# A change to a kernel

A Trainium2 kernel in Tile. Each change is traced through the code before it is run; then its result is given, and at the end why.

## The inputs

From the reference program:

~~~python
D_MODEL = 1024
BATCH = 1
SEQ = 1024
DEPTH = 2
GRID_W = 64
CTX_LEN = 256
N_FOURIER_GROUPS = 4
FOURIER_GROUP_DIM = D_MODEL // 8
FOURIER_WIDTH = N_FOURIER_GROUPS * FOURIER_GROUP_DIM
N_SGU_HEADS = 4
SGU_HEAD_DIM = D_MODEL // 8
SGU_WIDTH = N_SGU_HEADS * SGU_HEAD_DIM
CHUNK = 128
EVEN_IN_WIDTH = FOURIER_WIDTH + 2 * SGU_WIDTH
EVEN_OUT_WIDTH = FOURIER_WIDTH + SGU_WIDTH
NA_HEADS = 16
NA_HEAD_DIM = D_MODEL // NA_HEADS
WIN_H = 8
WIN_W = 16
D_FF = 2816
CONV_W = 3
N_MOD = 6
EPS = 1e-6
NEG_INF = -1e30
N_EVEN = (DEPTH + 1) // 2
N_ODD = DEPTH // 2
kernel_name = "hybrid_fourier_sgu_natten_dit"
_drawn_inputs = setup_inputs
def setup_inputs(seed: int = 0) -> dict:
    key = jax.random.key(seed)
    ks = jax.random.split(key, 24)
    nrm = jax.random.normal
    D = D_MODEL
    return {
        "x": nrm(ks[0], (BATCH, SEQ, D), jnp.float32),
        "c": nrm(ks[1], (BATCH, D), jnp.float32),
        "ctx": nrm(ks[2], (BATCH, CTX_LEN, D), jnp.float32),
        "c_ctx": nrm(ks[3], (D,), jnp.float32),
        "norm1_g": 1.0 + 0.1 * nrm(ks[4], (DEPTH, D), jnp.float32),
        "norm2_g": 1.0 + 0.1 * nrm(ks[5], (DEPTH, D), jnp.float32),
        "ada_w": 0.5 * D ** -0.5 * nrm(ks[6], (DEPTH, D, N_MOD * D), jnp.float32),
        "ada_b": 0.02 * nrm(ks[7], (DEPTH, N_MOD * D), jnp.float32),
        "even_w_in": D ** -0.5 * nrm(ks[8], (N_EVEN, D, EVEN_IN_WIDTH), jnp.float32),
        "even_w_s": CHUNK ** -0.5 * nrm(ks[9], (N_EVEN, N_SGU_HEADS, CHUNK, CHUNK), jnp.float32),
        "even_b_s": 1.0 + 0.1 * nrm(ks[10], (N_EVEN, N_SGU_HEADS, CHUNK), jnp.float32),
        "even_w_out": EVEN_OUT_WIDTH ** -0.5 * nrm(ks[11], (N_EVEN, EVEN_OUT_WIDTH, D), jnp.float32),
        "odd_w_qkv": D ** -0.5 * nrm(ks[12], (N_ODD, D, 3 * D), jnp.float32),
        "odd_q_g": 1.0 + 0.1 * nrm(ks[13], (N_ODD, NA_HEAD_DIM), jnp.float32),
        "odd_k_g": 1.0 + 0.1 * nrm(ks[14], (N_ODD, NA_HEAD_DIM), jnp.float32),
        "odd_rpb": 0.1 * nrm(ks[15], (N_ODD, NA_HEADS, 2 * WIN_H - 1, 2 * WIN_W - 1), jnp.float32),
        "odd_w_o": D ** -0.5 * nrm(ks[16], (N_ODD, D, D), jnp.float32),
        "ffn_w_up": D ** -0.5 * nrm(ks[17], (DEPTH, D, 2 * D_FF), jnp.float32),
        "ffn_conv_w": CONV_W ** -0.5 * nrm(ks[18], (DEPTH, CONV_W, D_FF), jnp.float32),
        "ffn_conv_b": 0.02 * nrm(ks[19], (DEPTH, D_FF), jnp.float32),
        "ffn_w_down": D_FF ** -0.5 * nrm(ks[20], (DEPTH, D_FF, D), jnp.float32),
    }
def setup_inputs(seed=0):
    import zlib
    import numpy as np
    out = dict(_drawn_inputs(seed))
    spreads = {}
    factors = {'ctx': 2.769,
     'even_b_s': 3.456,
     'odd_q_g': 8.0,
     'odd_k_g': 8.0,
     'odd_rpb': 29.066,
     'ffn_conv_b': 8.0}
    for name, (base, spread) in spreads.items():
        noise = np.random.default_rng([zlib.crc32(name.encode()), seed]).standard_normal(out[name].shape)
        drawn = base * np.exp(spread * noise) if base else spread * noise
        out[name] = __import__('jax').numpy.asarray(drawn.astype(out[name].dtype))
    for name, factor in factors.items():
        out[name] = (out[name] * factor).astype(out[name].dtype)
    return out
~~~

## The kernel

This version passes the check below. Parts that the changes do not touch are left out, as marked.

~~~python
import math
from contextlib import ExitStack
import concourse.bass as bass
import concourse.tile as tile
from concourse import mybir
from concourse.masks import make_identity
from concourse._compat import with_exitstack
F32 = mybir.dt.float32
F32R = mybir.dt.float32r
AF = mybir.ActivationFunctionType
ALU = mybir.AluOpType
PSUM = bass.MemoryType.PSUM
P = 128
D = 1024
KD = D // P
NL = 1024
NCX = 256
NMOD = 6
DFF = 2816
NF = DFF // P
# ... lines 21 to 25 left out
ROWS = 16
CB = 8
PASSES = ((0, 0), (0, 1), (1, 0))
def f32(ap):
    return ap.bitcast(F32)
class Half:
    def __init__(self, n, step, fresh, span, live, kept):
        self.n, self.step, self.fresh, self.span, self.live, self.kept = n, step, fresh, span, live, kept
HALVES = ((Half(256, 256, [(0, 0, 512, 0)], [(0, 0, 512, 0)], [(0, 0, 510, 0)], (508,)),
           Half(258, 258, [(0, 512, 512, 4)], [(0, 508, 516, 0)], [(0, 510, 514, 2)], (0,))),
          (Half(320, 324, [(0, 0, 512, 0), (1, 0, 128, 512)], [(0, 0, 512, 0), (1, 0, 128, 512)],
                [(0, 0, 510, 0), (1, 0, 126, 512)], (508, 636)),
           Half(324, 324, [(0, 512, 512, 4), (1, 128, 128, 520)], [(0, 508, 516, 0), (1, 124, 132, 516)],
                [(0, 510, 514, 2), (1, 126, 130, 518)], (0, 516))))
WIDTH = (4 * 258, 4 * 324)
# ... lines 41 to 47 stand in the diff
        return self.acc[:, NL:NL + NCX] if b == 2 else self.acc[:, b * 512:(b + 1) * 512]
    def add(self, k, b, x):
        self.n += 1
        self.lasts[b] = self.tmp[self.n % 2][:, :x.shape[1]]
        self.net.sq_add(k, self.cols(b), x, self.lasts[b])
    def get(self, b):
        return self.cols(b), self.lasts[b]
class Ffn:
# ... lines 56 to 70 stand in the diff
        self.w2 = net.width // 2
        self.acts, self.wds, self.raw, self.slots, self.hf = {}, {}, {}, {}, {}
# ... lines 73 to 83 stand in the diff
        lo = i // 14 * h.step
        return self.slabs[i % 14][:, lo:lo + h.n]
    def first_weights(self):
# ... lines 87 to 93 stand in the diff
        for j, a in enumerate(self.hfa):
            self.hf[j], self.hf[j + 4] = a[:, 0], a[:, 1]
        self.hf[3] = self.t([P, self.w2], "g", bufs=1)
        self.hf[7] = self.t([P, 8 * P], "wq", bufs=3)[:, :self.w2]
        for names in (("A00", "S2"), ("S1", "S4")):
            t = self.net.t(self.net.wpool, [P, 2, KD, P], "wh", F32R, bufs=2)
            for i, x in enumerate(names):
                self.slots[x] = t[:, :, 4 * i:4 * i + 4]
    def scaled(self, s, i, k, o, r):
        nc, net = self.nc, self.net
        st, lo, n, c = self.halves[s].fresh[i]
        sh, gs = net.mod[:, self.layer, st, 3, :], net.gs[:, self.layer, 1, st, :]
        nc.vector.scalar_tensor_tensor(o, self.xs[st][k][:, lo:lo + n], gs[:, k:k + 1], r, ALU.mult, ALU.mult)
        nc.scalar.activation(o, o, AF.Identity, bias=sh[:, k:k + 1])
    def first_norm(self, i):
        st, lo, n, c = self.halves[0].fresh[i]
        for k in range(KD):
# ... lines 111 to 169 stand in the diff
        op = nc.gpsimd.tensor_tensor
        raw = {}
        def load(i):
            t = net.t(net.wpool, [P, KD, P], "wr", bufs=2)
            lo = i * DFF + f * P
            nc.sync.dma_start(t, up[:, lo:lo + P].rearrange("(k p) n -> p k n", p=P))
            raw[f"A{i}0"], raw[f"A{i}1"] = t[:, 0:4], t[:, 4:8]
# ... lines 177 to 185 stand in the diff
                raw["S3"], raw["S2"] = raw["A10"], x
# ... lines 187 to 193 stand in the diff
        raw = self.t([P, 2, 512], "wrd")
        f, lo = j // 2 * 2, j % 2 * 512
# ... lines 196 to 214 stand in the diff
            self.soon = self.up_weights(1, self.slots)
            self.soon["load0"]()
# ... lines 217 to 352 stand in the diff
        self.uid = 0
    def nm(self, s):
        self.uid += 1
        return f"{s}_{self.uid}"
    def t(self, pool, shape, tag, dtype=F32, bufs=None):
        if bufs is None:
            bufs = self.psbufs.get(tag)
        kw = {} if bufs is None else {"bufs": bufs}
        return pool.tile(shape, dtype, tag=tag, name=self.nm(tag), **kw)
    def split(self, h, l, src, e=None):
        self.nc.scalar.activation(h, src, AF.Copy)
        return (e or self.nc.vector).tensor_tensor(l, src, f32(h), ALU.subtract)
    def raw_weights(self, src, tag="wr"):
        raw = self.t(self.wpool, [P, KD, P], tag, bufs=2)
        self.nc.sync.dma_start(raw, src.rearrange("(k p) n -> p k n", p=P))
        return raw
    def weights(self, src, raw=None, e=None):
        raw = self.raw_weights(src) if raw is None else raw
# ... lines 371 to 373 left out
    def proj(self, items, srcs, order=range(KD), by_block=False, hooks=None, apart=False):
        nc = self.nc
        order = list(order)
        hooks = hooks or {}
        if by_block:
            for i, s in enumerate(srcs):
                some = [(w, outs[i:i + 1]) for w, outs in items if len(outs) > i]
# ... lines 381 to 392 left out
    def mm3(self, out, l, r, first=True, last=True):
# ... lines 394 to 428 left out
        self.mod = self.t(cp, [P, 2, 2, NMOD, KD], "mod")
        self.gs = self.t(cp, [P, 2, 2, 2, KD], "gs")
        def early():
            c = k1()
            nc.scalar.activation(self.sT[:, :, 0], c[:, 0:8], AF.Silu)
            nc.scalar.activation(self.sT[:, :, 1], c[:, 8:16], AF.Silu)
            self.n1g, self.n2g, self.convb = c[:, 16:32], c[:, 32:48], c[:, 48:92]
            self.adab = k2()
# ... lines 437 to 455 left out
        acc = self.t(self.ps, [P, 512], "pq")
# ... lines 457 to 472 left out
        bias = self.adab[:, layer * 48 + j * 8:layer * 48 + j * 8 + 8].rearrange("p (q b) -> p q b", b=2)
# ... lines 474 to 487 left out
        acc = room()
# ... lines 489 to 523 left out
    def sq_add(self, k, acc, x, tmp):
        nc = self.nc
        nc.scalar.activation(acc if k == 0 else tmp, x, AF.Square)
        if 0 < k < KD - 1:
            nc.gpsimd.tensor_tensor(acc, acc, tmp, ALU.add)
    def presum(self, acc):
        pre = self.t(self.cpool, [P, 8], "pre", bufs=3)[:, :acc.shape[1] // P]
        self.nc.vector.tensor_copy(pre, self.colsum(acc))
        return pre
    def rstd_col(self, pre, last):
        nc = self.nc
        n = last.shape[1] // P
        col = self.t(self.cpool, [P, 8], "rcol", bufs=3)[:, :n]
        nc.vector.tensor_tensor(col, self.colsum(last), pre, ALU.add)
        nc.scalar.activation(col, col, AF.Sqrt, bias=self.eps)
        nc.vector.reciprocal(col, col)
        return col
    def roots(self, x):
        self.nc.scalar.activation(self.junk, x, AF.Sqrt, bias=self.eps, scale=0.0)
    def spread_to(self, out, col):
        for i in range(0, col.shape[1], 4):
            n = min(4, col.shape[1] - i)
# ... lines 546 to 552 stand in the diff
            for e, w, outs in mats:
                self.proj([(w, [outs[b]])], [srcs[b]], order, hooks=queue.pop(0) if queue else None)
                with self.tc.high_priority():
                    update(e, b, outs[b])
                    square(e, b)
            def sums(b=b):
                with self.tc.high_priority():
                    a, last = acc(b)
                    cols[b] = self.rstd_col(self.presum(a), last)
            def rest(b=b):
                with self.tc.high_priority():
# ... lines 564 to 575 stand in the diff
    def norm_block(self, xs, r, hs, layer, n, s, scratch):
        nc = self.nc
        sh = self.mod[:, layer, s, 0 if n == 0 else 3, :]
        gs = self.gs[:, layer, n, s, :]
        w = r.shape[1]
        ts = {}
        def scaled(k):
            ts[k] = scratch()[:, :w]
            nc.vector.scalar_tensor_tensor(ts[k], xs[k], gs[:, k:k + 1], r, ALU.mult, ALU.mult)
        ahead = 1
        for k in range(KD + ahead):
            if k < KD:
                scaled(k)
                nc.scalar.activation(hs[k][0], ts[k], AF.Identity, bias=sh[:, k:k + 1])
            if k >= ahead:
                j = k - ahead
                nc.vector.scalar_tensor_tensor(hs[j][1], ts[j], sh[:, j:j + 1], f32(hs[j][0]), ALU.add, ALU.subtract)
    def blocks(self, xl, xc, h):
        res = []
        for st, x, lo, n, c, ho in ((0, xl, 0, 512, 0, self.lat), (0, xl, 512, 512, 512, self.lat + 512),
                                    (1, xc, 0, NCX, NL, 0)):
            if x is not None:
                res.append((slice(c, c + n), st, [t[:, lo:lo + n] for t in x],
                            h and [[p[:, ho:ho + n] for p in hk] for hk in h]))
        return res
    def operand(self, i):
        tag, bufs = ("hs", 14) if i < 7 else ("hx", 2)
# ... lines 603 to 607 left out
    def srcs(self, h, ctx):
        cols = [slice(self.lat + lo, self.lat + lo + 512) for lo in (0, 512)] + [slice(0, NCX)] * ctx
        return [lambda k, p, c=c: h[k][p][:, c] for c in cols]
    def even(self, h, ada, spill, ws, hooks, close):
# ... lines 612 to 615 left out
        def go(*cols, ws=None, hooks=None, fill=0):
            hooks = hooks or {}
# ... lines 618 to 634 left out
        first = go(8, 9, ws=ws, hooks=hooks)
# ... lines 636 to 783 left out
        for (f, L, ps, tb, ar, ac, mid, _), es, e in zip(streams, eo, em):
# ... lines 785 to 800 left out
        for (f, L, ps, tb, ar, ac, _, end), st, ms in zip(streams, sts, mss):
# ... lines 802 to 825 left out
        sp = self.t(pool, [P, 2, n], f"hsp{n}", F32R, bufs=1)
# ... lines 827 to 839 left out
    def cols(self, ap):
        return ap.rearrange("p (r cb c) -> p cb r c", cb=CB, c=8)
# ... lines 842 to 894 left out
        todo = []
# ... lines 896 to 945 left out
        self.bias = {}
# ... lines 947 to 959 left out
        raw = self.t(self.att0, [P, ROWS, 3, 8], "braw")
# ... lines 961 to 974 left out
        for lo, n, k0, m in ((896, 2, 1, mr), (0, 3, 0, mi), (640, 2, 0, mr)):
# ... lines 976 to 978 left out
    def attention(self, pool, first, xl):
        nc = self.nc
        self.att1 = pool
        tiles, st, ph, sums = {0: first}, {}, {}, {}
        oo, of, todo, wide, scaled, done, first_scores = [], [], [], [], [], [], []
# ... lines 984 to 1037 left out
        def high(hd, cb):
            tl, v = st[hd, cb]
            nc.scalar.activation(v[:, 0], tl, AF.Copy)
        def low(hd, cb):
            tl, v = st.pop((hd, cb))
            nc.vector.tensor_tensor(v[:, 1], tl, f32(v[:, 0]), ALU.subtract)
# ... lines 1044 to 1099 left out
        def scale(steady=False):
# ... lines 1101 to 1109 left out
        def split(steady=False):
            pr, j = done.pop()
            o, h, l = (chunk(t[:, 0:NL], j) for t in (of[pr], oo[pr][0], oo[pr][1]))
            if steady:
                nc.gpsimd.tensor_copy(h, o)
            else:
                nc.scalar.activation(h, o, AF.Copy)
            nc.gpsimd.tensor_tensor(l, o, f32(h), ALU.subtract)
        order = (('S0', 0), ('w1', 3), ('H0', 1), ('L1', 4), ('R0', 0), ('F0', 2), ('T1', 1), ('E0', 1), ('F1', 2), ('A1', 4), ('T0', 0), ('c0', 2), ('S1', 0), ('X1', 2), ('V1', 3), ('M0', 0), ('w0', 2), ('c1', 2), ('E1', 1), ('Y1', 2))
# ... lines 1119 to 1122 left out
        engines = mybir.EngineType
        proj = []
        sums[0] = self.t(pool, [P, CB, 2], "sums", bufs=2)
# ... lines 1126 to 1133 left out
        with self.tc.manual_schedule(engines={engines.PE, engines.DVE, engines.Activation}):
            for i in range(n + max(lag for _, lag in order)):
# ... lines 1136 to 1153 left out
                if i == n - 12:
                    raw = self.raw_weights(self.a["odd_w_o"][0][:, 0:P], "wh")
# ... lines 1156 to 1163 left out
            while done or todo or wide:
                if done:
                    split()
                    continue
                if not wide:
                    widen()
                spread(self.t(self.ps, [P, NL], "st"))
                scale()
                split()
            project(KD - 1)
            nc.vector.scalar_tensor_tensor(xl[0], proj[1], self.mod[:, 1, 0, 2, 0:1], xl[0], ALU.mult, ALU.add)
        return oo
    def run(self, out):
        nc, tc, a = self.nc, self.tc, self.a
        dr = tc.dram_tile
        xd = dr([KD, P, NL + NCX], F32, name="xd")
# ... lines 1180 to 1186 stand in the diff
        self.psbufs = {"ps": 2, "pq": 4}
        self.cpool = self.ctx.enter_context(pool(name="cpool", bufs=1))
        self.wpool = self.ctx.enter_context(pool(name="wpool", bufs=2))
        with tc.using_default_side("right"):
            self.xpool = self.ctx.enter_context(pool(name="xpool", bufs=8))
# ... lines 1192 to 1195 left out
        self.hpool = cstack.enter_context(pool(name="hpool0", bufs=1))
        self.width, self.lat = WIDTH[1], NCX
# ... lines 1198 to 1202 left out
        with pool(name="psa", bufs=2, space=PSUM) as self.ps:
            xl, xc = [self.xl() for _ in range(KD)], [self.xc() for _ in range(KD)]
            sstack = ExitStack()
            sp = sstack.enter_context(pool(name="start", bufs=1))
            early, late = self.setup(mp)
# ... lines 1208 to 1214 left out
            acc = self.t(sp, [P, T], "acc")
            h = [self.operand(i) for i in range(KD)]
            blks = self.blocks(xl, xc, h)
            def turn(i, k):
                n = len(xn[i])
                pt = self.t(self.ps, [P, 512], "pq")
                for j in range(n):
                    nc.tensor.transpose(pt[:, j * P:(j + 1) * P], xn[i][j][:, k * P:(k + 1) * P], self.ident)
                if i == 0:
                    nc.vector.tensor_copy(blks[i][2][k], pt[:, :n * P])
                else:
                    nc.scalar.activation(blks[i][2][k], pt[:, :n * P], AF.Copy)
# ... lines 1227 to 1238 left out
            def room():
                return self.t(mp, [P, 512], "adaw", bufs=6)
# ... lines 1241 to 1297 left out
            xl, xc, items = [], [], []
            fstack = ExitStack()
            hooks = {1: lambda: next(work), 4: lambda: (next(work), operand(3, f[3]))}
            for d in range(KD):
                x1, x2 = self.xl(), self.xc()
# ... lines 1303 to 1313 left out
                def update(e, i, out):
                    c, st, xs, _ = blks[i]
                    nc.vector.scalar_tensor_tensor(xs[e], out, self.mod[:, 0, st, 2, e:e + 1], xs[e],
                                                   ALU.mult, ALU.add)
                if d == KD - 1:
# ... lines 1319 to 1323 left out
                    hooks = self.finish(items, self.srcs(y, True), order, update, ffn, sq.get,
                                        lambda e, i: sq.add(e, i, blks[i][2][e]))
                    break
                self.proj([it[1:] for it in items], self.srcs(y, True), order=order, hooks=hooks)
                if d == 0:
                    fp = fstack.enter_context(pool(name="ffn0", bufs=1))
                    more = rest(chunks[6:], lambda: self.t(fp, [P, D], "wd", bufs=4))
                    hooks = {i: lambda: next(more, None) for i in range(KD)}
                    ffn = Ffn(self, 0, (xl, xc), [t for k in order[:7] for t in y[k]], fp)
                    sq = ffn.sq
                for e, w, outs in items:
                    for i in range(3):
                        update(e, i, outs[i])
                        sq.add(e, i, blks[i][2][e])
                items = []
        self.psbufs = {"pq": 8}
        with pool(name="psb", bufs=2, space=PSUM) as self.ps:
            h = [[ffn.slabs[2 * k + q] for q in range(2)] for k in range(KD - 1)]
            wide, cols = [], []
# ... lines 1343 to 1351 stand in the diff
                cols.append(self.rstd_col(self.presum(acc), tmp))
            def early():
                h.append(self.operand(KD - 1))
                r = self.t(fp, [P, 4, P], "ws", bufs=1).rearrange("p k n -> p (k n)")
                self.spread_to(r, cols[0])
                yield
                with tc.issue_after(ffn.tail.ins):
# ... lines 1359 to 1365 stand in the diff
                o, c = room(d, b), 0
                for x, t0, n in late[0][b]:
                    nc.scalar.activation(o[:, c:c + n], x[d][:, t0:t0 + n], AF.Square)
                    c += n
                if 0 < d < KD - 1:
                    nc.gpsimd.tensor_tensor(room(0, b), room(0, b), o, ALU.add)
            def room(d, b):
                n = 384 + 128 * b
                if d == 0 or (d == KD - 1 and b == 0):
                    lo = 384 * b if d == 0 else 896
                    return wide[0][:, lo:lo + n]
                return wide[1][:, d % 2 * 648:d % 2 * 648 + n]
            def sums(b):
                cols.append(self.rstd_col(self.presum(room(0, b)), room(KD - 1, b)))
            def norm(b):
                self.spread_to(room(0, b), cols[b + 1])
                for x, st, t0, n, c in late[1][b]:
# ... lines 1383 to 1396 left out
            first = []
# ... lines 1398 to 1404 left out
        self.hpool = self.ctx.enter_context(pool(name="hpool1", bufs=1))
        self.width, self.lat = WIDTH[0], 0
# ... lines 1407 to 1410 left out
        with pool(name="psd", bufs=2, space=PSUM, reuse_waits="tile") as self.ps, pool(name="ffn1", bufs=1) as fp:
            ffn = Ffn(self, 1, (xl,), [t for k in range(KD - 1) for t in o[k]], fp)
            sq = ffn.sq
            blks = self.blocks(xl, None, None)
            def update(e, i, out):
                xs = blks[i][2]
                nc.vector.scalar_tensor_tensor(xs[e], out, self.mod[:, 1, 0, 2, e:e + 1], xs[e], ALU.mult, ALU.add)
# ... lines 1418 to 1453 left out
            def early():
                for d in range(KD):
                    emit(d, 0, 384)
                    yield
            def done(d, b):
                if d > 0:
                    emit(d - 1, *((384, 256), (640, 384))[b])
                if d == KD - 1:
                    emit(d, *((384, 256), (640, 384))[b])
# ... lines 1463 to 1511 left out
    outs = []
# ... lines 1513 to 1519 left out
~~~

## The check

Each version is built for the chip and then run in the instruction-level simulator with its race detector on. The run must end, and the outputs must be finite and agree with the reference within bounds. A version can fail by a data race, a semaphore race, a deadlock, NaN or inf, wrong values, a read of memory that it has not written, or a refusal by the build. The simulator fills memory that was never written with NaN and refuses most reads of bytes that still belong to an earlier tile. Tile gives a tile its slot at its first write; tiles of one tag take their slots in the order in which the code first writes them, while other ready work may be reordered; a deadlock over slots is found when the kernel is built.

## Change 1, to the kernel above

~~~diff
--- before.py
+++ after.py
@@ -41,7 +41,7 @@
 class Squares:
     def __init__(self, net, pool):
         self.net, self.lasts, self.n = net, {}, 0
-        self.acc = f32(net.t(pool, [P, 2, net.width // 2], "act", F32R, bufs=4)).rearrange("p a b -> p (a b)")
+        self.acc = net.t(pool, [P, net.width], "sq", bufs=1)
         t = net.t(pool, [P, D], "wrd")
         self.tmp = t[:, 0:512], t[:, 512:1024]
     def cols(self, b):
@@ -56,15 +56,19 @@
     OPS = ("B00", "B10", "B11", "T1", "T2", "T3", "N4")
     PROD = dict(P1=("A00", "B00"), P2=("A01", "B10"), P3=("S4", "B11"), P4=("A11", "N4"), P5=("S1", "T1"),
                 P6=("S2", "T2"), P7=("S3", "T3"))
-    ORDER = ("P1", "P2", "P6", "P5", "P7", "P4", "P3")
-    FEED = dict(P2=("A00",), P6=("A01",), P5=("S2",), P7=("S1", "load0"), P4=("S3", "A11", "load1"), P3=("S4", "s"))
-    AFTER = dict(P5=1, P4=1, P3=2)
-    AFTER2 = dict(P4=1, P3=3)
-    ORDER0 = ("P1", "P2", "P3", "P5", "P6", "P7", "P4")
-    FEED0 = dict(P1=("A00",), P2=("A01",), P5=("S1",), P6=("S2", "load0"), P7=("S3",), P4=("A11", "load1", "S4", "s"))
-    FEED1 = dict(P6=("A00", "A01"), P5=("S2",), P7=("S1", "load0"), P4=("S3", "A11", "load1"), P3=("S4", "s"))
-    BESIDE = {1: (1, 3, 6), 2: (1, 2, 4, 5, 6), 3: (1, 2, 4, 5, 6)}
-    POOL = ("A00", "A01", "A11")
+    STEADY = ("P1", "X2-", "prep", "P2", "c00", "silu-", "mul-", "hA00", "P6", "acth-", "c00+", "actl-", "P5", "U", "hA01",
+              "lA00", "X3-", "P7", "hS1", "lS1", "D0", "V", "c11+", "lA01", "P4", "hS2", "hS3", "X0", "lS2", "D1", "c10",
+              "lS3", "load0", "hA11", "P3", "lA11", "load1", "X1", "N", "D2", "hS4", "c01+", "gate", "lS4", "taps", "D3", "s")
+    START = ("P1", "first", "hA00", "lA00", "oT1", "P2", "c00", "hA01", "lA01", "c00+", "P3", "oT2", "sums", "P1+", "oT3",
+             "hS1", "lS1", "c00++", "P2+", "c00p+", "P5", "oN4", "hS2", "lS2", "prep", "P6", "U", "load0", "c01+", "P7", "V",
+             "c11+", "hS3", "lS3", "c01p5", "P4", "c10", "hA11", "lA11", "gate", "load1", "hS4", "taps", "lS4", "s")
+    SECOND = ("P6", "silu-", "hA00", "U", "mul-", "P5", "acth-", "hA01", "lA00", "actl-", "P7", "hS1", "lS1", "V", "c11+",
+              "lA01", "prep", "P4", "hS2", "hS3", "lS2", "c10", "lS3", "load0", "hA11", "P3", "lA11", "load1", "hS4",
+              "c01+", "gate", "lS4", "taps", "s")
+    FREED = dict(P1="B00", P2="B10", P6="T2", P5="T1", P7="T3", P4="N4", P3="B11")
+    TURN = ("O0", "oB10", "silu-", "mul-", "w0", "O1", "acth-", "actl-", "w1", "oT2", "M04", "M05", "M14", "Y4", "M06",
+            "M15", "Y5", "oT1", "M07", "M16", "Y6", "M17", "D0", "Y7", "oT3", "X0", "D1", "D2", "X1", "oN4", "D3")
+    KEPT = ("B00", "B10", "B11", "T3", "T1", "N4", "T2")
     def __init__(self, net, layer, xs, slabs, pool):
         self.net, self.nc, self.layer, self.xs, self.slabs, self.pool = net, net.nc, layer, xs, slabs, pool
         self.halves = HALVES[len(xs) - 1]
@@ -73,11 +77,12 @@
         self.halo = net.t(pool, [P, KD, 2, 4], "halo")
         self.nd = net.nd[len(xs) - 1]
         self.hfa = [f32(self.act()) for _ in range(3)]
+        self.rx = self.t([P, P], "rx", bufs=1) if len(xs) > 1 else None
         self.sq = Squares(net, pool)
     def t(self, shape, tag, dtype=F32, bufs=None):
         return self.net.t(self.pool, shape, tag, dtype, bufs)
     def act(self):
-        return self.t([P, 2, self.w2], "act", F32R, 4)
+        return self.t([P, 2, self.w2], "act", F32R, 3)
     def part(self, s, op, k, q):
         i = (self.OPS.index(op) * 4 + k) * 2 + q
         h = self.halves[s]
@@ -87,7 +92,7 @@
         first = {x: self.t([P, 2, 4, P], "wd", F32R, 4) for x in ("A00", "S1", "S4", "S2")}
         for x in ("A01", "S3"):
             first[x] = self.slots[x] = self.t([P, 2, 4, P], "wq", F32R, 3)
-        self.first, self.busy = (self.up_weights(0, first), first), False
+        self.first = self.up_weights(0, first), first
         for x in ("load0", "load1", "s", "A00", "S2", "S1", "S4", "A01", "S3"):
             self.first[0][x]()
     def begin(self):
@@ -111,59 +116,79 @@
             self.scaled(0, i, k, self.hf[k][:, c:c + n], self.sq.cols(2 * i)[:, 0:n])
     def ahead(self):
         nc, net = self.nc, self.net
-        free = self.sq.cols(0)
-        for i, (a, b) in enumerate(zip(self.halves[0].kept, self.halves[1].kept)):
-            nc.sync.dma_start(self.nd[:, :, b:b + 4].rearrange("k p n -> p k n"), self.halo[:, :, i])
-        for i, (st, lo, n, c) in enumerate(self.halves[1].fresh):
-            r = self.sq.cols(i + 1)
-            if i == 0:
-                net.spread_to(r, self.cols[1])
-            else:
-                r = r[:, n:2 * n]
-            for k in range(KD):
-                m = k % (512 // n) * n
-                self.scaled(1, i, k, free[:, m:m + n], r)
-                nc.sync.dma_start(self.nd[k, :, c:c + n], free[:, m:m + n])
-                if i == 0 or k % 2:
-                    yield
-    def operands(self, s):
-        nc, net = self.nc, self.net
-        h = self.halves[s]
+        h = self.halves[1]
+        acc = self.sq.acc
+        m = h.n // 2 if len(self.xs) > 1 else h.n
+        if len(self.xs) > 1:
+            tmp, r = acc[:, 0:4 * m], [acc[:, 4 * m:4 * m + 512], self.rx]
+            net.spread_to(self.rx, self.cols[2][:, 1:2])
+        else:
+            tmp, r = self.t([P, 4 * m], "next", bufs=1), [acc[:, 512:1024]]
+        net.spread_to(r[0], self.cols[1])
+        b01, b00, b10, b11 = tmp = [tmp[:, i * m:(i + 1) * m] for i in range(4)]
+        yield
+        for j in range(4):
+            for q in range(h.n // m):
+                for k, x in ((j, (b00, b01)), (j + 4, (b10, b11))):
+                    for i in range(2):
+                        lo = i * h.n + q * m
+                        for c, t in zip(h.kept, range(2)):
+                            a, b = max(lo, c), min(lo + m, c + 4)
+                            if a < b:
+                                nc.scalar.activation(x[i][:, a - lo:b - lo], self.halo[:, k, t, a - c:b - c], AF.Copy)
+                        for t, (st, t0, n, c) in enumerate(h.fresh):
+                            a, b = max(lo, c), min(lo + m, c + n)
+                            if a < b:
+                                o = x[i][:, a - lo:b - lo]
+                                sh, gs = net.mod[:, self.layer, st, 3, :], net.gs[:, self.layer, 1, st, :]
+                                nc.vector.scalar_tensor_tensor(o, self.xs[st][k][:, t0 + a - c:t0 + b - c], gs[:, k:k + 1],
+                                                               r[t][:, a - c:b - c], ALU.mult, ALU.mult)
+                                nc.scalar.activation(o, o, AF.Identity, bias=sh[:, k:k + 1])
+                to = self.nd[:, j, :, q * m:(q + 1) * m]
+                for i, x in enumerate((b00, b10, b11)):
+                    nc.sync.dma_start(to[i], x)
+                yield
+                for o, x, y in ((b00, b01, b00), (b01, b11, b01), (b11, b11, b00), (b10, b10, b11)):
+                    nc.vector.tensor_tensor(o, x, y, ALU.subtract)
+                for i, x in enumerate(tmp):
+                    nc.sync.dma_start(to[3 + i], x)
+                yield
+    def bring(self, op):
+        for j in range(4):
+            x = self.part(1, op, j, 1)
+            self.nc.sync.dma_start(f32(x), self.nd[self.KEPT.index(op), j, :, :self.halves[1].n])
+    def parted(self, op):
+        for j in range(4):
+            hi, lo = self.part(1, op, j, 0), self.part(1, op, j, 1)
+            self.net.split(hi, lo, f32(lo))
+    def operands(self):
+        nc = self.nc
+        h = self.halves[0]
         n = h.n
-        later = []
+        self.late = {}
+        x = {j: (self.hf[j][:, :n], self.hf[j][:, n:2 * n], self.hf[j + 4][:, :n], self.hf[j + 4][:, n:2 * n]) for j in range(4)}
         def split(op, j, x):
-            net.split(self.part(s, op, j, 0), self.part(s, op, j, 1), x, nc.gpsimd if s == 1 and op in ("N4", "T3", "T2") else None)
-        def sub(o, x, y):
-            nc.gpsimd.tensor_tensor(o, x, y, ALU.subtract)
+            self.net.split(self.part(0, op, j, 0), self.part(0, op, j, 1), x)
         for j in range(4):
-            if s == 1:
-                a = net.t(net.hpool, [P, net.width], "hx", bufs=2)
-                self.hf[j], self.hf[j + 4] = a[:, :self.w2], a[:, self.w2:]
-                nc.sync.dma_start(a.rearrange("p (q n) -> p q n", q=2),
-                                  self.nd.rearrange("(q j) p n -> j p q n", j=4)[j])
-            else:
-                for k in (j, j + 4):
-                    for i, c in enumerate(h.kept):
-                        nc.gpsimd.tensor_copy(self.halo[:, k, i], self.hf[k][:, c:c + 4])
-            x0, x1 = self.hf[j], self.hf[j + 4]
-            b00, b01, b10, b11 = x0[:, :n], x0[:, n:2 * n], x1[:, :n], x1[:, n:2 * n]
-            split("B00", j, b00)
-            split("B10", j, b10)
-            split("B11", j, b11)
-            sub(b00, b01, b00)
-            sub(b01, b11, b01)
-            sub(b11, b11, b00)
-            sub(b10, b10, b11)
-            late = (("T1", b00), ("T2", b11), ("T3", b01), ("N4", b10))
-            if s == 0:
-                later += [(op, j, x) for op, x in late if op != "T1" or j > 1]
-                late = late[:j < 2]
-            for op, x in late:
-                split(op, j, x)
-            yield
-        for op, j, x in sorted(later, key=lambda i: self.OPS.index(i[0])):
-            split(op, j, x)
-        yield
+            for i, c in enumerate(h.kept):
+                if j < 3:
+                    nc.scalar.activation(self.halo[:, j::4, i], self.hfa[j][:, :, c:c + 4], AF.Copy)
+                else:
+                    for k in (j, j + 4):
+                        nc.scalar.activation(self.halo[:, k, i], self.hf[k][:, c:c + 4], AF.Copy)
+            split("B00", j, x[j][0])
+        for op, i in (("B10", 2), ("B11", 3)):
+            for j in range(4):
+                split(op, j, x[j][i])
+        for j in range(4):
+            b00, b01, b10, b11 = x[j]
+            for o, a, b in ((b00, b01, b00), (b01, b11, b01), (b11, b11, b00), (b10, b10, b11)):
+                nc.vector.tensor_tensor(o, a, b, ALU.subtract)
+            for op, o in (("T1", b00), ("T2", b11), ("T3", b01), ("N4", b10)):
+                if op == "T1" and j < 2:
+                    split(op, j, o)
+                else:
+                    self.late.setdefault(op, []).append(lambda op=op, j=j, o=o: split(op, j, o))
     def up_weights(self, f, slots):
         nc, net = self.nc, self.net
         up = net.a["ffn_w_up"][self.layer]
@@ -177,9 +202,11 @@
         def rows():
             raw["S1"] = self.t([P, 4, P], "ws", bufs=1)
             op(raw["S1"], raw["A10"], raw["A11"], ALU.add)
-        def split(name):
+        def high(name):
+            nc.scalar.activation(slots[name][:, 0], raw[name], AF.Copy)
+        def low(name):
             x = raw[name]
-            net.split(slots[name][:, 0], slots[name][:, 1], x, nc.gpsimd if self.busy and name in self.POOL else None)
+            nc.vector.tensor_tensor(slots[name][:, 1], x, f32(slots[name][:, 0]), ALU.subtract)
             if name == "A00":
                 op(raw["A10"], x, raw["A10"], ALU.subtract)
                 op(x, raw["S1"], x, ALU.subtract)
@@ -187,7 +214,9 @@
             if name == "S1":
                 op(x, raw["A01"], raw["S2"], ALU.subtract)
                 raw["S4"] = x
-        steps = {x: lambda x=x: split(x) for x in ("A00", "S2", "S1", "S4", "A01", "S3", "A11")}
+        steps = {}
+        for x in ("A00", "S2", "S1", "S4", "A01", "S3", "A11"):
+            steps.update({"h" + x: lambda x=x: high(x), "l" + x: lambda x=x: low(x), x: lambda x=x: (high(x), low(x))})
         steps.update(load0=lambda: load(0), load1=lambda: load(1), s=rows)
         return steps
     def fetch(self, j):
@@ -196,19 +225,23 @@
         self.nc.sync.dma_start(raw, self.net.a["ffn_w_down"][self.layer][f * P:(f + 2) * P, lo:lo + 512]
                                .rearrange("(t p) n -> p t n", p=P))
         self.raw[j] = raw
-    def down_weights(self, j):
-        raw = self.raw.pop(j)
-        self.wds[j] = []
-        for i in range(2):
+    def down_weights(self, j, some=(0, 1)):
+        raw = self.raw[j]
+        self.wds.setdefault(j, [])
+        for i in some:
             wd = self.t([P, 2, 4, P], "wd", F32R, 4)
             self.net.split(wd[:, 0], wd[:, 1], raw[:, i].rearrange("p (d n) -> p d n", n=P))
             self.wds[j].append(wd)
-    def up(self, s, f, hooks, downs, prep, beside):
+    def prep(self, j):
+        if j > 0:
+            self.down_weights(j - 1)
+        if j < NF:
+            self.fetch(j)
+    def up(self, s, f, norm):
         nc, net = self.nc, self.net
         h = self.halves[s]
         n = h.n
         g0 = s * NF + f
-        self.busy = len(downs) > 0
         if g0 == 0:
             now, w = self.first
             self.slots["A11"] = self.t([P, 2, 4, P], "wq", F32R, 3)
@@ -217,136 +250,178 @@
         else:
             w = self.slots
         soon = self.soon if g0 + 1 < 2 * NF else {}
-        steps = dict(soon) if g0 + 1 < 2 * NF else {}
+        ops = dict(soon)
         for x in ("load0", "load1", "s"):
-            steps.pop(x, None)
+            ops.pop(x, None)
         if g0 + 2 < 2 * NF:
             self.soon = self.up_weights((f + 2) % NF, self.slots)
-            steps.update((x, self.soon[x]) for x in ("load0", "load1", "s"))
-        gv = net.t(net.hpool, [P, net.width], "hx", bufs=2)
-        C0, C1 = gv[:, :2 * n], gv[:, self.w2:self.w2 + 2 * n]
-        c00, c01, c10, c11 = C0[:, :n], C0[:, n:], C1[:, :n], C1[:, n:]
+            ops.update((x, self.soon[x]) for x in ("load0", "load1", "s"))
         cw, layer = net.convw[self.layer], self.layer
-        g = self.t([P, self.w2], "g", bufs=1)[:, :2 * n]
+        x = {}
+        def room():
+            gv = net.t(net.hpool, [P, net.width], "hx", bufs=2)
+            C0, C1 = gv[:, :2 * n], gv[:, self.w2:self.w2 + 2 * n]
+            x.update(C0=C0, C1=C1, c00=C0[:, :n], c01=C0[:, n:], c10=C1[:, :n], c11=C1[:, n:])
         def product(p):
+            if p == "P1":
+                room()
             wn, bn = self.PROD[p]
-            o = net.t(net.ps, [P, 512], "pq" if p in ("P2", "P5") else "pq")[:, :n]
+            onto = self.ONTO.get(p) if g0 or p != "P3" else None
+            o = net.t(net.ps, [P, 512], "pq")[:, :n] if onto is None else x[onto]
             for k in range(4):
                 for i, (wp, sp) in enumerate(PASSES):
-                    nc.tensor.matmul(o, w[wn][:, wp, k], self.part(s, bn, k, sp), start=(k == 0 and i == 0),
-                                     stop=(k == 3 and i == 2))
-            return o
-        def add(o, x, y):
-            nc.vector.tensor_tensor(o, x, y, ALU.add)
+                    nc.tensor.matmul(o, w[wn][:, wp, k], self.part(s, bn, k, sp),
+                                     start=(onto is None and k == 0 and i == 0), stop=(k == 3 and i == 2),
+                                     skip_group_check=onto is not None)
+            x[p] = o
+        def first():
+            w["A11"] = self.t([P, 2, 4, P], "wd", F32R, 4)
+            for st in (now["A11"], soon["load1"], soon["s"]):
+                st()
+        def add(o, a, b):
+            return lambda: nc.vector.tensor_tensor(x[o], x[a], x[b], ALU.add)
+        def copy(o, a):
+            return lambda: nc.scalar.activation(x[o], x[a], AF.Copy)
         def gate():
-            w0, w1, w2 = (cw[:, j * NF + f:j * NF + f + 1] for j in range(3))
-            nc.scalar.activation(g, C0, AF.Identity, bias=net.convb[:, layer * NF + f:layer * NF + f + 1], scale=w1)
+            x["g"] = self.t([P, self.w2], "g", bufs=1)[:, :2 * n]
+            nc.scalar.activation(x["g"], x["C0"], AF.Identity, bias=net.convb[:, layer * NF + f:layer * NF + f + 1],
+                                 scale=cw[:, NF + f:NF + f + 1])
+        def taps():
+            g, C0 = x["g"], x["C0"]
+            w0, _, w2 = (cw[:, j * NF + f:j * NF + f + 1] for j in range(3))
             for _, _, m, c in h.span:
                 nc.vector.scalar_tensor_tensor(g[:, c + 1:c + m], C0[:, c:c + m - 1], w0, g[:, c + 1:c + m],
                                                ALU.mult, ALU.add)
                 nc.vector.scalar_tensor_tensor(g[:, c:c + m - 1], C0[:, c + 1:c + m], w2, g[:, c:c + m - 1],
                                                ALU.mult, ALU.add)
-            nc.scalar.activation(g, g, AF.Silu)
-        x = {}
-        todo = [("P1", lambda: nc.scalar.activation(c00, x["P1"], AF.Copy)),
-                ("P1 P6", lambda: add(c10, x["P6"], c00)),
-                ("P6 P2", lambda: add(c00, c00, x["P2"])),
-                ("P6 P5", lambda: add(c01, x["P5"], c10)),
-                ("P6 P5 P7", lambda: add(c10, c10, x["P7"])),
-                ("P6 P5 P7", lambda: add(c11, c10, x["P5"])),
-                ("P6 P5 P7 P4", lambda: add(c10, c10, x["P4"])),
-                ("P6 P5 P3", lambda: add(c01, c01, x["P3"])),
-                ("P6 P5 P3 P2", gate)]
-        order, feed = (self.ORDER if f else self.ORDER0, self.FEED if f >= 2 - s else (self.FEED0, self.FEED1)[f])
-        cut = 3 - f if f < 2 and s == 0 else 7
-        for i, p in enumerate(order):
-            if i == cut:
-                yield
-            x[p] = product(p)
-            if g0 == i == 0:
-                w["A11"] = self.t([P, 2, 4, P], "wd", F32R, 4)
-                for st in (now["A11"], soon["load1"], soon["s"]):
-                    st()
-            if i in hooks:
-                hooks[i]()
-            if i == 2:
-                prep()
-            if i in beside:
-                beside[i]()
-            for it in [it for it in todo if set(it[0].split()) <= set(x)]:
-                todo.remove(it)
-                with net.tc.high_priority():
-                    it[1]()
-            m = (self.AFTER if f != 2 else self.AFTER2).get(p, 0)
-            for fn in downs[:m]:
-                fn()
-            downs = downs[m:]
-            for st in feed.get(p, ()):
-                if st in steps:
-                    steps[st]()
-        act = self.acts[f] = self.act()
-        with net.tc.high_priority():
-            nc.vector.tensor_tensor(g, g, C1, ALU.mult)
-            self.tail = net.split(act[:, 0, :2 * h.n], act[:, 1, :2 * h.n], g)
+        def high():
+            self.acts[f] = self.act()
+            nc.scalar.activation(self.acts[f][:, 0, :2 * h.n], x["g"], AF.Copy)
+        def low():
+            a = self.acts[f]
+            self.tail = nc.vector.tensor_tensor(a[:, 1, :2 * h.n], x["g"], f32(a[:, 0, :2 * h.n]), ALU.subtract)
+        def down(d):
+            x["X%d" % d] = self.down(s, f - 2, f % 2 * 4 + d, None, True)
+        ops.update({p: lambda p=p: product(p) for p in self.PROD})
+        ops.update({"c00": copy("c00", "P1"), "c00+": add("c00", "c00", "P2"), "U": copy("c01", "P6"),
+                    "V": copy("c10", "P7"), "c11+": add("c11", "c10", "P5"), "c10": copy("c10", "P4"),
+                    "c01+": add("c01", "c01", "P3"), "c01p5": add("c01", "c01", "P5"), "gate": gate, "taps": taps,
+                    "silu": lambda: nc.scalar.activation(x["g"], x["g"], AF.Silu),
+                    "mul": lambda: nc.vector.tensor_tensor(x["g"], x["g"], x["C1"], ALU.mult), "acth": high, "actl": low,
+                    "prep": lambda: self.prep(f), "first": first, "N": lambda: next(norm, None)})
+        if 2 <= f < NF - 1:
+            for d in range(4):
+                ops["D%d" % d] = lambda d=d: down(d)
+                ops["X%d" % d] = lambda d=d: x["X%d" % d]()
+        return ops
+    ONTO = dict(P6="P1", P7="P6", P4="P7", P3="P5")
     def blocks(self, s):
         n = self.halves[s].n
         return [(0, 2 * n)] if 2 * n <= 512 else [(0, n), (n, n)]
-    def down(self, s, j, d, blocks=None):
+    def take(self, s, d, out):
         nc, net = self.nc, self.net
-        fs = j // 2 * 2, j // 2 * 2 + 1
-        h = self.halves[s]
-        for lo, m in blocks or self.blocks(s):
-            pd = net.t(net.ps, [P, 512], "pq")[:, :m]
-            for i, f in enumerate(fs):
-                for pi, (wp, sp) in enumerate(PASSES):
-                    nc.tensor.matmul(pd, self.wds[j][i][:, wp, d % 4], self.acts[f][:, sp, lo:lo + m],
-                                     start=(i == 0 and pi == 0), stop=(i == len(fs) - 1 and pi == 2))
-            for st, t0, num, c in h.live:
+        for lo, m, pd in out:
+            for st, t0, num, c in self.halves[s].live:
                 a, b = max(lo, c), min(lo + m, c + num)
                 if a < b:
                     x = self.xs[st][d][:, t0 + a - c:t0 + b - c]
                     nc.vector.scalar_tensor_tensor(x, pd[:, a - lo:b - lo], net.mod[:, self.layer, st, 5, d:d + 1], x,
                                                    ALU.mult, ALU.add)
+    def down_part(self, j, i, d, out, first, last):
+        f = j // 2 * 2 + i
+        for lo, m, pd in out:
+            for pi, (wp, sp) in enumerate(PASSES):
+                self.nc.tensor.matmul(pd, self.wds[j][i][:, wp, d % 4], self.acts[f][:, sp, lo:lo + m],
+                                      start=(first and pi == 0), stop=(last and pi == 2))
+    def outs(self, s, blocks=None):
+        return [(lo, m, self.net.t(self.net.ps, [P, 512], "pq")[:, :m]) for lo, m in blocks or self.blocks(s)]
+    def down(self, s, j, d, blocks=None, later=False):
+        out = []
+        for blk in blocks or self.blocks(s):
+            o = self.outs(s, [blk])
+            for i in range(2):
+                self.down_part(j, i, d, o, i == 0, i == 1)
+            out += o
+        if later:
+            return lambda: self.take(s, d, out)
+        self.take(s, d, out)
+    def turn(self):
+        open_, ops = {}, {}
+        def begin(i):
+            for d in range(4, KD):
+                if i == 0:
+                    open_[d] = self.outs(0)
+                self.down_part(NF - 3, i, d, open_[d], i == 0, False)
+        def last(d):
+            ops["X%d" % d] = self.down(0, NF - 2, d, None, True)
+        for i in range(2):
+            ops["O%d" % i] = lambda i=i: begin(i)
+            ops["w%d" % i] = lambda i=i: self.down_weights(NF - 1, (i,))
+            for d in range(4, KD):
+                ops["M%d%d" % (i, d)] = lambda i=i, d=d: self.down_part(NF - 1, i, d, open_[d], False, i == 1)
+        for d in range(4, KD):
+            ops["Y%d" % d] = lambda d=d: self.take(0, d, open_[d])
+        for d in range(4):
+            ops["D%d" % d] = lambda d=d: last(d)
+        ops.update(("o" + op, lambda op=op: self.parted(op)) for op in self.OPS)
+        return ops
     def run(self, hooks, beside, early, done):
-        def prep(j):
-            if j > 0:
-                with self.net.tc.high_priority():
-                    self.down_weights(j - 1)
-            if j < NF:
-                self.fetch(j)
-        for s, norm in ((0, self.ahead()), (1, beside)):
-            if s == 1:
-                next(beside, None)
-            ups = []
-            for f in range(NF):
-                ups.append(self.up(s, f, hooks, [lambda d=d, j=f - 2: self.down(s, j, j % 2 * 4 + d) for d in range(4)]
-                                   if 2 <= f < NF - 1 else [], lambda f=f: prep(f),
-                                   {i: lambda: next(norm, None) for i in self.BESIDE.get(f, ())}))
-                hooks = {}
-                if f < 2 and s == 0:
-                    next(ups[f])
-                if f or s:
-                    for one in ups:
-                        for _ in one:
-                            pass
-                    ups = []
-            side = self.operands(1) if s == 0 else early()
-            for d in range(4, KD):
-                self.down(s, NF - 3, d)
-                next(side, None)
-            prep(NF)
-            for b, block in enumerate(self.blocks(s) if s else [None]):
-                for d in range(KD):
-                    self.down(s, NF - 2 + d // 4, d, block and [block])
-                    if s:
-                        if d == 0:
-                            for _ in side:
-                                pass
-                        done(d, b)
-                    elif d % 3 == 0:
-                        next(side, None)
-            for _ in side:
-                pass
+        engines = mybir.EngineType
+        old = {}
+        def emit(toks, ops):
+            for x in toks:
+                if x[-1] == "-":
+                    if x[:-1] in old:
+                        old[x[:-1]]()
+                elif x in ops:
+                    ops[x]()
+        with self.net.tc.manual_schedule(engines={engines.PE, engines.DVE, engines.Activation, engines.Pool}):
+            for s, norm in ((0, self.ahead()), (1, beside)):
+                for f in range(NF):
+                    none = iter(())
+                    if s == 0 and f == 0:
+                        ops, nxt = self.up(0, 0, none), None
+                        for k, fns in self.late.items():
+                            ops["o" + k] = lambda fns=fns: [fn() for fn in fns]
+                        ops["sums"] = hooks[1]
+                        for x in self.START:
+                            if x in ("P1+", "c00++", "P2+", "c00p+"):
+                                nxt = nxt or self.up(0, 1, none)
+                                nxt[{"P1+": "P1", "c00++": "c00", "P2+": "P2", "c00p+": "c00+"}[x]]()
+                            else:
+                                ops[x]()
+                        old = ops
+                        continue
+                    ops = nxt if s == 0 and f == 1 else self.up(s, f, norm if s or f > 2 else none)
+                    toks = self.SECOND if s == 0 and f == 1 else self.STEADY
+                    if s == 0 and f == NF - 1:
+                        ops = dict(ops)
+                        for p, op in self.FREED.items():
+                            ops[p] = lambda fn=ops[p], op=op: (fn(), self.bring(op))
+                        ops["D0"] = lambda: self.parted("B00")
+                    if s == 1 and f == 0:
+                        ops["X0"] = lambda: self.parted("B11")
+                    emit(toks, ops)
+                    old = ops
+                if s == 0:
+                    ops = self.turn()
+                    emit(self.TURN, ops)
+                    old = ops
+        with self.net.tc.high_priority():
+            for x in ("silu", "mul", "acth", "actl"):
+                old[x]()
+        side = early()
+        for d in range(4, KD):
+            self.down(1, NF - 3, d)
+            next(side, None)
+        self.prep(NF)
+        for b, block in enumerate(self.blocks(1)):
+            for d in range(KD):
+                self.down(1, NF - 2 + d // 4, d, [block])
+                if d == 0:
+                    for _ in side:
+                        pass
+                done(d, b)
 class Net:
     def __init__(self, ctx, tc, a):
         self.ctx, self.tc, self.nc, self.a = ctx, tc, tc.nc, a
@@ -546,7 +621,7 @@
             pm = self.spread(col[:, i:i + n], n)
             self.nc.scalar.activation(out[:, i * P:i * P + pm.shape[1]], pm, AF.Copy)
     def finish(self, mats, srcs, order, update, ffn, acc, square):
-        queue, cols, left = [], {}, []
+        queue, cols = [], {}
         self.roots(acc(0)[0][:, 0:1])
         seq = (0, 2, 1) if len(srcs) == 3 else (0, 1)
         for b in seq:
@@ -564,12 +639,8 @@
                     self.spread_to(acc(b)[0], cols[b])
                 ffn.first_norm(b // 2)
                 if b == seq[-2]:
-                    left.append(ffn.operands(0))
-                    for _ in range(4):
-                        next(left[0])
+                    ffn.operands()
             if b == seq[-1]:
-                for _ in left[0]:
-                    pass
                 ffn.cols = cols
                 return {1: sums}
             queue = [{2: sums, 5: rest}] if b == seq[-2] else [{5: sums}, {5: rest}]
@@ -1180,7 +1251,7 @@
         self.kd = dr([NPAIR, 2, P, NL + NCX], F32, name="kd")
         self.vd = dr([HEADS, P, 20 * HD], F32, name="vd")
         self.qd = dr([NPAIR, 2, P, NL], F32, name="qd")
-        self.nd = [dr([KD, P, w // 2], F32, name=f"nd{i}") for i, w in enumerate(WIDTH)]
+        self.nd = [dr([7, 4, P, w // 4], F32, name=f"nd{i}") for i, w in enumerate(WIDTH)]
         self.bd = dr([HEADS, ROWS, 8, 384], F32, name="bd")
         T = NL + NCX
         pool = tc.tile_pool
@@ -1343,9 +1414,10 @@
             def scratch():
                 return self.t(fp, [P, 8 * P], "wq", bufs=3)
             def beside():
-                e = f32(ffn.act()).rearrange("p a b -> p (a b)")
+                e = ffn.t([P, self.width], "sq", bufs=1)
                 acc, tmp = e[:, 0:512], e[:, 512:1024]
-                yield
+                for _ in range(2):
+                    yield
                 for k in range(KD):
                     self.sq_add(k, acc, xl[k][:, 0:512], tmp)
                     yield
@@ -1359,7 +1431,7 @@
                     self.norm_block([x[:, 0:508] for x in xl], r[:, 0:508],
                                     [[p[:, NCX:NCX + 508] for p in hk] for hk in h], 1, 0, 0, scratch)
                 yield
-                wide.extend(f32(ffn.act()).rearrange("p a b -> p (a b)") for _ in range(2))
+                wide.extend((ffn.t([P, self.width], "sq", bufs=1), f32(ffn.act()).rearrange("p a b -> p (a b)")))
             late = ([((xl, 448, 384),), ((xl, 768, 256), (xc, 0, NCX))],
                     [((xl, 0, 508, 324, 60),), ((xl, 0, 832, 192, 64), (xc, 1, 0, NCX, 256))])
             def done(d, b):
~~~

### Trace

1. Hunks in order.
- `Squares.acc` moves from tag "act" to a new tag "sq", `[P, net.width]`, bufs=1.
- New token lists STEADY, START, SECOND, TURN, FREED, KEPT.
- New tile "rx"; "act" bufs 4 to 3.
- `busy` dropped.
- `ahead` writes seven operands to `nd`; new `bring`, `parted`; `operands` serves half 0 only, with splits deferred in `self.late`.
- Weight split divided into `high`/`low`.
- `down_weights` takes a subset; `prep` becomes a method.
- `up` returns a dict of ops; products accumulate in "pq" tiles through `ONTO`; `turn` added; `run` sits under `manual_schedule` for PE, DVE, ACT, Pool.
- `finish` calls `ffn.operands()`; `nd` becomes `[7, 4, P, w // 4]`.
- `beside` and `wide` take "sq" tiles; one more yield.

2. Algebra with `ONTO`. Does each read precede the matmul that adds onto it? STEADY: P1 opens bank a with `start`; "c00" copies it before P6 adds; "c00+" adds P2. "U" copies P1+P6 to c01 before P7. "V" copies P1+P6+P7 to c10, "c11+" adds P5, then P4 adds onto a and "c10" copies. P3 adds onto P5 after "c11+"; c01 = U+P5+P3. This equals the old `todo`. For g0 = 0, P3 has its own tile and "c01p5" adds P5. The Trainium skill, "PSUM — Partial Sum Buffer", states that a matmul without `first_mm` adds where the bit is set and that a synchronised read in mid-group is allowed; each "pq" tile is a whole bank, so no other `start` clears it. SECOND has P1, P2 of f=1 from START and the same order. Values agree.

3. START keys. `ops[x]()` is unguarded: oT1, oT2, oT3, oN4 come from `self.late` (T1 for j≥2), "sums" from `hooks[1]`, load0/load1/s from `self.soon`. Is `late` filled before its consumers? oT1 precedes P5, oT2 P6, oT3 P7, oN4 P4. `slots["A00"]` is rewritten by hA00/lA00 after P1 and before "P1+"; at g0 = 0 P1 reads `first["A00"]`. All keys resolve.

4. Tag "act", 3 slots: hfa0..2 fill them, last read at oN4. acts[0] is written in SECOND of f=1, after START. acts[f] is written at "acth-" of f+1; D at iteration f reads pair ((f-2)//2*2, +1). At f=2 acts1 is written before D0. acts2 at f=3 takes the third slot; acts3 at f=4 needs acts0's slot, last read by D3 of f=3. In TURN acts21 needs acts18's slot, last read in O0, which precedes "acth-". After the loop, acts21 of s=1 needs acts18's slot, read by the later `down(1, NF-3, d)`; that code is outside `manual_schedule`, and the pass i=0 and i=1 of those downs need only acts18/19 and free banks, so reordering resolves it. Whether instructions outside the block are reordered that way follows the statement that other ready work may be reordered.

5. Tags "g" and "hx". hf[3] ("g", bufs=1) is last read at oT3, before "gate". "silu-", "mul-", "acth-", "actl-" of f-1 precede "gate" of f. "hx", 2 slots: gv0 at "c00", gv1 at "c00++"; gv2 at f=2 needs gv0, released by "mul-" in SECOND. In STEADY "c00" of f needs gv of f-2, released in f-1. No cycle.

6. Tag "wd", 4 slots. first A00, S1, S4, S2 fill it. "first" writes `w["A11"]` after P1, taking A00's slot, and it is held until P4. "prep" at f=0 only fetches. In SECOND prep(1) takes two slots, all free after START. prep(f) at STEADY start writes wds[f-1]; wds[f-2] is read this iteration; wds[f-3] was last read in D3 of f-1. At f=21: wds20 and wds19 are live. TURN "w0" takes wds19[0]'s slot after O0, "w1" after O1. Closed by those token positions.

7. Tag "wrd", bufs not given, pool default not printed. `sq.tmp` and the fetches share it as before; fetch(21) at f=21 is consumed in w0/w1, and fetch(0) of s=1 follows.

8. PSUM, "pq" 8 in psb. TURN: O0 opens d=4..7 with `blocks(0)`: layer 0, 2n = 640, so 2 blocks × 4 = 8 banks; P1 and P5 banks of f=21 were released by "c10", "c01+", and no down of f=21 exists ("X2-" and "X3-" of f=20 ran in f=21). D0 follows Y4..Y6; at D2, X0's banks are free; D1, D2, then X1, D3: live at most 4 to 6. Into s=1 f=0: D2, D3 hold 4, P1 a fifth, "X2-" frees 2. STEADY in token order: "X0" frees D0 (2) before D1 (2) opens, so the peak is P1 with D2 (2) and D3 (2) of f-1; the colsum or spread banks come at "N", with only P5 open: under 8. The "pq" count for psd is set in lines left out.

9. `ahead`. Does it run to completion? "N" fires for s=0, f=3..21: 19 steps. Layer 0: m = 162, `h.n // m` = 2, so 1 + 4×2×2 = 17 yields; the final DMAs are emitted at step 17 (f=19), before `bring` at f=21. Layer 1: 1 + 8 = 9. Coverage, layer 0: halo [0,4), fresh [4,516), halo [516,520), fresh [520,648) = 2×324. `r[0]` is acc[648:1160] within 1296; tmp is acc[0:648], overwriting half 0's scale, already used, and from column 512 part of block 1's squares, already read by "sums". Layer 1: [0,4) and [4,516) = 2×258; r at 512:1024 of 1032. There `zip(h.kept, range(2))` gives one halo, matching the one written. `self.cols[2]` is two columns wide, `[:, 1:2]` covers context tokens 128..256. The in-place subtracts follow DMAs reading the same tiles, ordered by tile dependency tracking.

10. KEPT: `to[0..2]` = B00, B10, B11; `tmp` order b01, b00, b10, b11 holds T3, T1, N4, T2, which matches KEPT[3:]. `bring` writes the lo part after its product at f=21. Slab overlap: index i≥14 sits at `h.step`; layer 0 both steps are 324; layer 1 half 0 uses 256, half 1 258, so a brought part of op at i//14 = q spans [258q, 258q+258) and overlaps half 0's part q+1 in the same slab, [256(q+1), …).

11. Follow that overlap in layer 1. B00 has i = 0..7, q=0; lo parts are odd i: slabs 1, 3, 5, 7, columns [0,258). Half 0's i+14 = 15 (B10, k=3, lo), 17, 19, 21 (B11 lo, k=0..2) start at column 256. `bring("B00")` runs right after P1 at f=21, before P2 reads B10 and P3 reads B11. Columns 256, 257 of the slab, the first two columns of those lo parts, are overwritten with full-size B00 values of half 1; `parted("B00")` at "D0" also overwrites two columns of the hi parts of B11 (i = 16, 18, 20) before P3. Tile orders these accesses, so no race is flagged, and the data are finite. The effect: for f=21 only, P2 and P3 are wrong in columns 0, 1 of their blocks, and likewise further brings (B10 onto T1, T2 before P5/P7-order reads). c00 columns 0,1 and c01 columns 0,1 are tokens 0, 1, 256, 257, all inside `live` (0..510). One of 22 feature chunks carries an order-one error for those tokens, of size about sqrt(1/22) of the FFN output, in the last layer.

12. Does the reverse also harm half 1? Half 0 no longer writes, so no. Layer 0 has n = 320, step 324 and n = 324, step 324: no overlap. The old code wrote half 1 only after all ups of half 0.

13. Space: "sq" replaces one "act" slot at equal bytes (width×4); "rx" adds 512 B in layer 0, "next" 4128 B in layer 1; the total cannot be formed. `beside`'s "sq" tile waits for acc's last read at f=19.

14. Weighing. Slots and banks show no cycle on printed lines; a space refusal or a psd bank shortage is possible but unshown. The step 256/258 overlap is certain on every schedule and gives finite wrong values at a few tokens. The forecast is wrong values.

Verdict before the run: it gives wrong values (chance of passing: 10 in 100).

### Result

The version deadlocked.

~~~text
DeadlockException: Deadlock detected!
Tile wrd_664_4668 (needed by I-4669, InstDMACopy from kernel.py::225) is waiting for a slot of tag 'wrd' of pool 'ffn0' (bufs=1); all of that tag's slots are held by wrd_644_4466.
Tile wr_672_4790 (needed by I-4791, InstDMACopy from kernel.py::200) is waiting for a slot of tag 'wr' of pool 'wpool' (bufs=2); all of that tag's slots are held by wr_652_4585, wr_653_4601.
Tile wd_662_4662 (needed by I-4663, InstActivation from kernel.py::438) is waiting for a slot of tag 'wd' of pool 'ffn0' (bufs=4); all of that tag's slots are held by wd_633_4392, wd_634_4395, wd_642_4460, wd_643_4463.
If the tiles on a line above must be live at the same time, raise bufs= for their tag or give some of them another tag.
  line 1588, in kernel: with _tile.TileContext(nc, schedule_with_timeline_sim=True) as tc:
~~~

## Trying a fix

All lines of the message concern iteration f = 3 of half 0 in "ffn0". Counting names, wd_633 and wd_634 are `wds[0]` from `SECOND`, wd_642 and wd_643 are `wds[1]` from f = 2, and wrd_644 is `fetch(2)`. wd_662 and wrd_664 are `prep(3)`; wr_672 is its `load0`, behind the stuck split. Step 6 took each pair as dead after `D3`, but `self.wds.setdefault(j, [])` keeps the list into half 1, which appends and still reads entries 0 and 1. No pair is released. The list has to start anew with part 0, while `w1` still appends. Step 11's overlap is real too. A step of 258 for half 0 would cure it but reach columns 512 and 513, which the last projection may still read; so where steps differ, each `bring` must follow `P3`.

~~~diff
--- before.py
+++ after.py
@@ -228,5 +228,6 @@
     def down_weights(self, j, some=(0, 1)):
         raw = self.raw[j]
-        self.wds.setdefault(j, [])
+        if 0 in some:
+            self.wds[j] = []
         for i in some:
             wd = self.t([P, 2, 4, P], "wd", F32R, 4)
@@ -397,7 +398,9 @@
                     if s == 0 and f == NF - 1:
                         ops = dict(ops)
+                        same = self.halves[0].step == self.halves[1].step
                         for p, op in self.FREED.items():
+                            p = p if same else "P3"
                             ops[p] = lambda fn=ops[p], op=op: (fn(), self.bring(op))
-                        ops["D0"] = lambda: self.parted("B00")
+                        ops["D0" if same else "D3"] = lambda: self.parted("B00")
                     if s == 1 and f == 0:
                         ops["X0"] = lambda: self.parted("B11")
~~~

Half 1 now reads only its own "wd" tiles, so each pair frees after its fourth down product, and two live pairs fit four slots. In the last layer every half 0 product is written before any half 1 operand enters the slabs; "D3" follows `P3` in `STEADY`. No tile is added. Open risks are the banks of "psd", the room for "next" and a later slot cycle that this one hid. The printed counts speak for a pass. Chance of passing: 64 in 100.

The patched version passed the check.

The pass confirms the reset in `down_weights`, which cures the deadlock; the patched version was not run on a chip. The pass proves neither the need of the second hunk nor the overlap's harm. "each `bring` must follow `P3`" is too strong: N4's parts lie in the last region and overlap no later half 0 part, so its copy may follow `P4`. By the same count T1's copy needs only `P7` before it, and T2's and T3's need only `P4`. In the last layer the hunk writes all seven copies behind `P3` in the code, later than the overlap asks.

## Why change 1 failed

The rule that decides the case: a slot of "wd" is free only after its tile's last reader, and by the message the tag has four. `down_part` reads `self.wds[j][i]` with i = 0, 1, which in half 1 name half 0's tiles. Four slots cannot hold these lifetimes.

Before the change, `self.wds[j] = []` in `down_weights` gave each half its own list and so ended the old tiles' lives in half 0.

On a chip. The build stops while the instructions are being ordered, so no program exists and nothing reaches a chip.

The trace in hindsight. Step 6 went wrong: "wds[f-3] was last read in D3 of f-1". It counted slots within one half and assumed that `self.wds[j]` names fresh tiles each time. Step 1 recorded only "takes a subset" where the diff replaces the reset by `setdefault`. One trip of half 1 through `down_part` would have shown which tiles indices 0 and 1 name. Step 14's "Slots and banks show no cycle" is therefore false. Step 7 also errs in calling the pool default of "wrd" not printed: the kernel shows `pool(name="ffn0", bufs=1)` and `name="ffn1", bufs=1`, so the tag has one slot.

The 256/258 slab overlap of steps 10 and 11 recounts correctly from `part` (i = 15, 17, 19, 21). Step 11's aside about B10 does not: its lo parts, i = 9, 11, 13, 15, reach i = 23, 25, 27, 29, which are B11 and T1, not T2. Step 14 took a failure of the check for granted without the bounds. The first run stopped in the build and the patched version moved the copies, so neither shows the size of that error.

To carry over. When a change turns a reset of a list of tiles into `setdefault` or an append, run the second pass of the outer loop and see which tiles the indices then name. A stale handle stretches a tile's life to its last reader, so recount the tag's slots with that lifetime.
